# A change to a kernel

A Trainium2 kernel in Tile. Each change is traced through the code before it is run; then its result is given, and at the end why.

## The inputs

From the reference program:

~~~python
D_MODEL = 1024
BATCH = 1
SEQ = 512
DEPTH = 2
N_EVEN = (DEPTH + 1) // 2
N_ODD = DEPTH // 2
M_WIDTH = D_MODEL // 2
M_HEADS = 4
M_HEAD_DIM = M_WIDTH // M_HEADS
M_CONV = 4
QKV_BLOCK = 4
M_CHUNK = 64
S_WIDTH = D_MODEL // 2
S_GROUP = 16
S_GROUPS = S_WIDTH // S_GROUP
S_STATE = 64
DT_MIN = 1e-3
DT_MAX = 1e-1
IN_EVEN = 2 * M_WIDTH + S_WIDTH
MIX_EVEN = M_WIDTH + S_WIDTH
H_EXPAND = 128
H_HEADS = D_MODEL // H_EXPAND
H_WIDTH = H_HEADS * H_EXPAND
H_CHUNK = 64
IN_ODD = 4 * H_WIDTH
D_FF = -(-8 * D_MODEL // (3 * 256)) * 256
EPS = 1e-6
GRID_W = 64
CHUNK = 128
Q_BLOCK = 128
N_HEADS = 8
N_KV_HEADS = 2
HEAD_DIM = 64
GQA_GROUP = N_HEADS // N_KV_HEADS
ATTN_WIDTH = N_HEADS * HEAD_DIM
KV_WIDTH = N_KV_HEADS * HEAD_DIM
SG_HEADS = 8
SG_HEAD_DIM = 64
SG_WIDTH = SG_HEADS * SG_HEAD_DIM
MIX_WIDTH = ATTN_WIDTH + SG_WIDTH
IN_WIDTH = ATTN_WIDTH + 2 * KV_WIDTH + 2 * SG_WIDTH
D_FF_2 = 2816
CONV_W = 3
ROPE_THETA = 10000.0
_drawn_inputs = setup_inputs
def setup_inputs(seed=0):
    out = dict(first_inputs(seed))
    for name, value in second_inputs(seed + 1).items():
        if name != "x":
            out[name + "_2"] = value
    return out
def setup_inputs(seed=0):
    import zlib
    import numpy as np
    out = dict(_drawn_inputs(seed))
    spreads = {}
    factors = {'ab_conv_b': 3.871,
     'ab_a_re': 8.0,
     'ab_b_glu': 8.0,
     'c_lb_raw': 7.497,
     'q_norm_g_2': 7.096,
     'k_norm_g_2': 7.112,
     'sg_norm_g_2': 6.507,
     'sg_b_2': 3.343,
     'conv_b_2': 5.971}
    for name, (base, spread) in spreads.items():
        noise = np.random.default_rng([zlib.crc32(name.encode()), seed]).standard_normal(out[name].shape)
        drawn = base * np.exp(spread * noise) if base else spread * noise
        out[name] = __import__('jax').numpy.asarray(drawn.astype(out[name].dtype))
    for name, factor in factors.items():
        out[name] = (out[name] * factor).astype(out[name].dtype)
    return out
~~~

## The kernel

This version passes the check below. Parts that the changes do not touch are left out, as marked.

~~~python
from contextlib import ExitStack, nullcontext
import numpy as np
import concourse.bass as bass
import concourse.tile as tile
from concourse import mybir
from concourse._compat import with_exitstack
F32 = mybir.dt.float32
F32R = mybir.dt.float32r
AF = mybir.ActivationFunctionType
ALU = mybir.AluOpType
AX = mybir.AxisListType
PSUM = bass.MemoryType.PSUM
L = 512
D = 1024
KD = 8
# ... lines 16 to 19 left out
def _constants():
# ... lines 21 to 28 left out
    inv = 1.0 / (10000.0 ** (np.arange(0, 32, 2, dtype=np.float32) / np.float32(32.0)))
# ... lines 30 to 34 left out
    for nm, a in (("cos", cos), ("sin", sin)):
        parts[nm] = a.reshape(NT, 128, 64).transpose(1, 0, 2).reshape(128, NT * 64).astype(np.float32)
    off, cols = {}, 0
    for nm, a in parts.items():
# ... lines 39 to 96 left out
        for nm, a in v:
# ... lines 98 to 101 left out
def tile_blocks(ctx: ExitStack, tc: tile.TileContext, A: dict, P: dict, off: dict, cst: bass.AP, out: bass.AP, phases=None, taps=None):
    nc = tc.nc
    V, S, G, T, Q = nc.vector, nc.scalar, nc.gpsimd, nc.tensor, nc.sync
# ... lines 105 to 111 left out
    def act(out, in_, func=AF.Copy, scale=1.0, bias=None, accum=None):
        kw = {}
        if bias is not None:
            kw["bias"] = bias
        if accum is not None:
            kw["accum_out"] = accum
        S.activation(out=out, in_=in_, func=func, scale=scale, **kw)
    def tt(out, a, b, op=ALU.mult, eng=None):
        return (eng or V).tensor_tensor(out=out, in0=a, in1=b, op=op)
    def stt(out, a, s, b, op0=ALU.mult, op1=ALU.add):
        return V.scalar_tensor_tensor(out=out, in0=a, scalar=s, in1=b, op0=op0, op1=op1)
    def ts(out, a, s1, op0=ALU.mult, s2=None, op1=None, eng=None):
        kw = {"op1": op1} if op1 is not None else {}
        (eng or V).tensor_scalar(out=out, in0=a, scalar1=s1, scalar2=s2, op0=op0, **kw)
    const = ctx.enter_context(tc.tile_pool(name="const", bufs=1))
    resid = ctx.enter_context(tc.tile_pool(name="resid", bufs=1))
    raw_p = ctx.enter_context(tc.tile_pool(name="raw", bufs=3))
    w_p = ctx.enter_context(tc.tile_pool(name="w", bufs=3))
    ev = ctx.enter_context(tc.tile_pool(name="ev", bufs=2))
    sm = ctx.enter_context(tc.tile_pool(name="sm", bufs=2))
    mm_p = ctx.enter_context(tc.tile_pool(name="mm", bufs=4, space=PSUM))
    aux_p = ctx.enter_context(tc.tile_pool(name="aux", bufs=3, space=PSUM))
# ... lines 134 to 137 left out
    def chain_tile():
        return aux_p.tile([128, 512], F32, tag="chain", name="chain", bufs=1)
    def cpart(nm):
        o, n = _OFF[nm]
# ... lines 142 to 149 left out
        G.tensor_tensor(out=out, in0=in_, in1=mhalf[:, 0:in_.shape[1]], op=ALU.pow)
    vec = const.tile([128, P["vec"].shape[1]], F32, name="vec")
    cols = {}
    for nm, (k, c, n) in off.items():
        if k == "vec":
            cols[nm] = [vec[:, c + i:c + i + 1] for i in range(n)]
    def vpart(nm):
        _, c, n = off[nm]
        return vec[:, c:c + n]
    fetched = {}
    def fetch_w(W, k0, nk, c0, nco):
        n = nk * nco
        raw = raw_p.tile([128, 1024], F32, tag="raw", name="raw")
        Q.dma_start(
            out=raw[:, 0:n].rearrange("p (k m) -> p k m", k=nk),
            in_=W[k0 * 128:(k0 + nk) * 128, c0:c0 + nco].rearrange("(k p) m -> p k m", p=128),
        )
        return raw
    def load_w(W, k0, nk, c0, nco):
        n = nk * nco
        raw = fetched.pop((k0, nk, c0, nco), None) or fetch_w(W, k0, nk, c0, nco)
# ... lines 171 to 173 left out
        tt(wl[:, 0:n], raw[:, 0:n], wh[:, 0:n].bitcast(F32), ALU.subtract)
        return tuple(t[:, 0:n].rearrange("p (k m) -> p k m", k=nk) for t in (wh, wl))
    def split(hi, lo, x, g):
        act(hi, x, scale=g)
        return stt(lo, x, g, hi.bitcast(F32), ALU.mult, ALU.subtract)
    def proj_fm(*a, **kw):
        for _ in proj_steps(*a, **kw):
            pass
    def proj_steps(specs, xh, xl, K, outer_first=True, kfirst=0, first_tile=None):
        groups = []
        i = 0
        while i < len(specs):
            n = 2 if (i == 0 and outer_first) else 1
            groups.append(specs[i:i + n])
            i += n
        for gi, grp in enumerate(groups):
            ps = [[(first_tile if first_tile and gi == 0 else mm_tile)() for _ in range(2)] for _ in grp]
            done = 0
            for k0 in list(range(kfirst, K, 4)) + list(range(0, kfirst, 4)):
                nk = min(4, K - k0)
                ws = [load_w(W, k0, nk, c0, 256) for W, c0, _ in grp]
                if len(grp) > 1:
                    for k in range(nk):
                        for ci, (wh, wl) in enumerate(ws):
# ... lines 198 to 207 left out
            for ci, (_, _, evict) in enumerate(grp):
# ... lines 209 to 211 left out
    def proj_fine(specs, xh, xl, K):
        loads = [(W, k0, min(4, K - k0), c0, 256) for W, c0, _ in specs for k0 in range(0, K, 4)]
        ahead = [load_w(*loads[0])]
        for W, c0, evict in specs:
            ps = [mm_tile() for _ in range(2)]
            for k0 in range(0, K, 4):
                nk = min(4, K - k0)
                loads.pop(0)
                if loads:
                    ahead.append(load_w(*loads[0]))
                wh, wl = ahead.pop(0)
                for m in range(2):
                    for k in range(nk):
                        passes(ps[m], wh, wl, k, m, xh[k0 + k], xl[k0 + k], k0 + k == 0, k0 + k == K - 1)
                        if k0 + k == K - 1:
                            evict(m, ps[m])
                        yield
    def passes(ps, wh, wl, k, m, xh, xl, first, last):
        h, l = wh[:, k, m * 128:(m + 1) * 128], wl[:, k, m * 128:(m + 1) * 128]
        T.matmul(ps, h, xh, start=first, stop=False)
        T.matmul(ps, h, xl, start=False, stop=False)
        T.matmul(ps, l, xh, start=False, stop=last)
    FULL = slice(0, 512)
    HALF = (slice(0, 256), slice(256, 512))
    def halves(loads, fetch, products, after=None, begin=None):
# ... lines 237 to 239 left out
        def run(h):
            order = loads if h == 0 else loads[-3:] + loads[:-3]
            for n, key in enumerate(order):
                ws = get(key)
                if n + 1 < len(order):
                    kept[order[n + 1]] = get(order[n + 1])
                elif h == 1 and after:
                    after()
                if h == 0 and n >= len(order) - 3:
                    held[key] = ws
                yield from products(h, key, ws, order)
# ... lines 251 to 254 left out
    def fm_halves(specs, xh, xl, K, tiles, late=None, **kw):
        loads = [(0, k0) for k0 in range(0, K, 4)] if len(specs) == 1 else TWO
        def products(h, key, ws, order):
            i, k0 = key
            nk = min(4, K - k0)
            mine = [k for c, k in order if c == i]
            for m in range(2):
# ... lines 262 to 265 left out
                if k0 == mine[-1]:
                    if late is None:
                        specs[i][2](m, o, HALF[h], key == order[-1])
                    else:
                        late.append((specs[i][2], m, o, HALF[h]))
# ... lines 271 to 273 left out
    ENGINES = {T.engine}
    def weave(gen, plan):
        for i, _ in enumerate(gen):
            for f in plan.get(i, ()):
                f()
    def proj_last(specs, n, xh, xl, K, b):
        proj_fm(specs[:-n], xh, xl, K, outer_first=False)
        tiles = [[mm_tile() for _ in range(2)] for _ in range(n)][::-1]
        with tc.manual_schedule(engines=ENGINES):
# ... lines 283 to 294 left out
    def proj_first(specs, b):
        tiles = [[mm_tile() for _ in range(2)] for _ in range(2)]
        if b.swap:
            tiles.reverse()
        late = []
        with tc.manual_schedule(engines=ENGINES):
            first, second = fm_halves(specs[:2], b.xh, b.xl, KD, tiles, late, begin=b.begin)
            weave(first, first_plan(b))
            plan = second_plan(b)
            plan[5] = [lambda: flush(late, 4)]
            weave(second, plan)
            flush(late, 4)
        proj_fm(specs[2:], b.xh, b.xl, KD, outer_first=False, first_tile=aux_tile)
    def flush(late, n):
        for f, *a in late[:n]:
            f(*a)
        del late[:n]
    def proj_tm(W, c0, nco, xh, xl, K, evict, b=None):
        if b:
            late = []
            with tc.manual_schedule(engines=ENGINES):
                first, second = tm_halves(W, c0, nco, xh, xl, K, evict, late, begin=b.begin)
                weave(first, first_plan(b))
                plan = second_plan(b)
                plan[3].append(lambda: flush(late, 2))
                weave(second, plan)
                flush(late, 2)
        else:
            ps = [mm_tile() for _ in range(NT)]
            for _ in tm_steps(W, c0, nco, xh, xl, K, ps, range(NT), evict):
                pass
    def tm_halves(W, c0, nco, xh, xl, K, evict, late=None, **kw):
        ps = [mm_tile() for _ in range(NT)]
        step = 1024 // nco
        def products(h, k0, ws, order):
            for tb in (2 * h, 2 * h + 1):
                o = ps[tb][:, 0:nco]
                for k in range(step):
                    tm_passes(o, *ws, k, xh[k0 + k], xl[k0 + k], tb, k0 == order[0] and k == 0, k0 == order[-1] and k == step - 1)
                if k0 == order[-1]:
                    if late is None:
                        evict(tb, o)
                    else:
                        late.append((evict, tb, o))
                yield
        return halves(list(range(0, K, step)), lambda k0: load_w(W, k0, step, c0, nco), products, **kw)
    def tm_fine(W, c0, nco, xh, xl, K, evict):
        ps = [mm_tile() for _ in range(NT)]
        step = 1024 // nco
        ahead = load_w(W, 0, step, c0, nco)
        for k0 in range(0, K, step):
            ws = ahead
            if k0 + step < K:
                ahead = load_w(W, k0 + step, step, c0, nco)
# ... lines 349 to 355 left out
    def fm_pair(specs, xh, xl, halves_k):
        ps = [[mm_tile() for _ in range(2)] for _ in specs]
        loads = [(i, k0) for k0 in halves_k for i in range(2)]
        ahead = [load_w(specs[i][0], k0, 4, specs[i][1], 256) for i, k0 in loads[:2]]
        for n in range(0, len(loads), 2):
            ws, ahead = ahead, []
            for k in range(4):
# ... lines 363 to 368 left out
                if k == 1 and n + 2 < len(loads):
                    ahead.append(load_w(specs[loads[n + 2][0]][0], loads[n + 2][1], 4, specs[loads[n + 2][0]][1], 256))
                if k == 3 and n + 2 < len(loads):
                    ahead.append(load_w(specs[loads[n + 3][0]][0], loads[n + 3][1], 4, specs[loads[n + 3][0]][1], 256))
                yield
    def tm_passes(o, wh, wl, k, xh, xl, tb, first, last):
        sl = slice(tb * 128, (tb + 1) * 128)
        T.matmul(o, xh[:, sl], wh[:, k, :], start=first, stop=False)
        T.matmul(o, xl[:, sl], wh[:, k, :], start=False, stop=False)
        T.matmul(o, xh[:, sl], wl[:, k, :], start=False, stop=last)
    def tm_steps(W, c0, nco, xh, xl, K, ps, tbs, evict):
        step = 1024 // nco
        for k0 in range(0, K, step):
            nk = min(step, K - k0)
            wh, wl = load_w(W, k0, nk, c0, nco)
# ... lines 384 to 393 left out
    def acc_sq(acc, j, src, sl=FULL, last=False):
        if j == 0:
            act(acc[:, sl], src, AF.Square)
        else:
            n = sl.stop - sl.start
            sq = ev.tile([128, 512], F32, tag="sq", name="sq")
            act(sq[:, 0:n], src, AF.Square)
            tt(acc[:, sl], acc[:, sl], sq[:, 0:n], ALU.add, eng=V if last else G)
    def col_stats(acc, n, r=None, tbs=range(NT)):
        ps = aux_tile()
        c = slice(tbs[0], tbs[-1] + 1)
        for tb in tbs:
            T.matmul(ps[:, tb:tb + 1], acc[:, tb * 128:(tb + 1) * 128], ones, start=True, stop=True)
        ms = sm.tile([128, NT], F32, tag="ms", name="ms")
        ts(ms[:, c], ps[:, c], 1.0 / n, ALU.mult, EPS, ALU.add)
        if r is None:
            r = sm.tile([128, NT], F32, tag="rcol", name="rcol")
        pow_mhalf(r[:, c], ms[:, c])
        return r
    def bcast_psum(r, tbs=range(NT)):
        ps = aux_tile()
        for tb in tbs:
            T.matmul(ps[:, tb * 128:(tb + 1) * 128], r[:, tb:tb + 1].to_broadcast([128, 128]), ident, start=True, stop=True)
        return ps
    def bcast_rows(r):
        ps = bcast_psum(r)
        rb = ev.tile([128, 512], F32, tag="rb", name="rb", bufs=1)
        V.tensor_copy(out=rb, in_=ps)
        return rb
    xT = [resid.tile([128, 512], F32, name=f"x{j}") for j in range(KD)]
    def xs_tiles():
        return (
            [resid.tile([128, 512], F32R, tag=f"xh{j}", name=f"xh{j}") for j in range(KD)],
            [resid.tile([128, 512], F32R, tag=f"xl{j}", name=f"xl{j}") for j in range(KD)],
        )
    def acc_tile():
        return ev.tile([128, 512], F32, tag="acc", name="acc", bufs=1)
    def pre_norm(g, update=None):
        xh, xl = xs_tiles()
        acc = acc_tile()
        for j in range(KD):
            src = (update(j) if update else None) or xT[j]
            split(xh[j], xl[j], src, g[j])
            acc_sq(acc, j, src)
        return xh, xl, col_stats(acc, D)
    class Bound:
        def __init__(self, mix, g, gn, rows, first=None):
            self.mix, self.g, self.gn, self.first = mix, g, gn, first
            self.acc = ev.tile([128, 512], F32, tag="accm", name="accm", bufs=1)
            self.accx = acc_tile()
            self.rm = sm.tile([128, NT], F32, tag="rm", name="rm")
            self.r = sm.tile([128, NT], F32, tag="rcol", name="rcol")
            self.rb = ev.tile([128, 512], F32, tag="rb", name="rb", bufs=1) if rows else None
# ... lines 447 to 451 left out
        def evict(self, j):
            def f(m, ps, sl=FULL, late=False):
                with tc.high_priority(400) if late else nullcontext():
                    acc_sq(self.acc, j + m, ps, sl, last=late)
                    act(self.mix[j + m][:, sl], ps, scale=self.g[j + m])
            return f
        def post(self, h):
            with tc.high_priority(400):
                col_stats(self.acc, D, self.rm, (2 * h, 2 * h + 1))
        def rows(self, h):
            ps = bcast_psum(self.rm, (2 * h, 2 * h + 1))
            self.rbm = ev.tile([128, 256], F32, tag="rbm", name="rbm")
            with tc.high_priority(400):
                self.prev = V.tensor_copy(out=self.rbm, in_=ps[:, HALF[h]])
        def update(self, h, lo, hi):
# ... lines 467 to 469 left out
            for j in range(lo, hi):
                with tc.issue_after(self.prev.ins):
                    if j < KD:
                        mix, x = self.mix[j][:, sl], xT[j][:, sl]
# ... lines 474 to 479 left out
                        act(self.xh[j][:, sl], x, scale=self.gn[j])
                    if j >= 2:
                        j -= 2
                        self.prev = stt(self.xl[j][:, sl], xT[j][:, sl], self.gn[j], self.xh[j][:, sl].bitcast(F32), ALU.mult, ALU.subtract)
        def squares(self, h, lo, hi):
            for j in range(lo, hi):
                acc_sq(self.accx, j, xT[j][:, HALF[h]], HALF[h])
        def pre(self, h):
            col_stats(self.accx, D, self.r, (2 * h, 2 * h + 1))
        def pre_rows(self, h):
            if self.rb is not None:
                ps = bcast_psum(self.r, (2 * h, 2 * h + 1))
                V.tensor_copy(out=self.rb[:, HALF[h]], in_=ps[:, HALF[h]])
    def ffn_first(layer, bound, gn, rows, nxt):
        with tc.tile_pool(name=f"ffa{layer}", bufs=1) as gp, tc.tile_pool(name=f"fft{layer}", bufs=2) as tp:
            rb = bound.rb
# ... lines 496 to 498 left out
            def ev1(c):
                def f(m, ps, sl=FULL):
                    t = silu.get(c + m)
                    if t is None:
                        t = silu[c + m] = tp.tile([128, 512], F32, tag="t1", name="t1")
                    tt(t[:, sl], ps, rb[:, sl])
                    act(t[:, sl], t[:, sl], AF.Silu)
                return f
            def ev3(c):
                def f(m, ps, sl=FULL):
                    i = c + m
                    t = tp.tile([128, 512], F32, tag="t3", name="t3")[:, sl]
                    tt(t, ps, rb[:, sl])
                    tt(t, t, silu[i][:, sl])
                    act(gh[i][:, sl], t)
                    tt(gl[i][:, sl], t, gh[i][:, sl].bitcast(F32), ALU.subtract)
# ... lines 515 to 521 left out
            mix += [gp.tile([128, 512], F32, name=f"mix{j}") for j in range(4, KD)]
            bound = Bound(mix, cols["norm_g"][(layer * 4 + 3) * 8:(layer * 4 + 4) * 8], gn, rows, nxt)
            proj_last([(W2, j * 128, bound.evict(j)) for j in range(0, KD, 2)], 1, gh, gl, FF, bound)
        return bound
    def ffn_second(layer, last):
        xh, xl, rcol = pre_norm(cols["ffn_norm_g_2"][layer * 8:(layer + 1) * 8])
        with tc.tile_pool(name=f"fb{layer}", bufs=1) as gp, tc.tile_pool(name=f"fbt{layer}", bufs=2) as tp:
            rb = bcast_rows(rcol)
# ... lines 530 to 538 left out
            def conv(ch, ps):
                buf = cbuf[nxt[0] % len(cbuf)]
                nxt[0] += 1
                tt(buf[:, 1:513], ps, rb)
                w = [cw[(layer * 3 + i) * 44 + ch] for i in range(3)]
                y = tp.tile([128, 512], F32, tag="y", name="y")
                act(y, buf[:, 1:513], AF.Identity, scale=w[1], bias=cb[layer * 44 + ch])
                stt(y, buf[:, 0:512], w[0], y)
                stt(y, buf[:, 2:514], w[2], y)
# ... lines 548 to 555 left out
            def evu(c):
                def f(m, ps):
# ... lines 558 to 561 left out
                    tt(gl[i], y, gh[i].bitcast(F32), ALU.subtract)
                return f
            W = A["w_up_2"][layer]
            specs = []
            for c in range(0, FF, 2):
                specs += [(W, c * 128, evg(c)), (W, (FF + c) * 128, evu(c))]
            proj_fm(specs, xh, xl, KD)
            Wd = A["w_down_2"][layer]
            def add(j):
                def f(m, ps, sl=FULL, _=None):
                    x = xT[j + m][:, sl]
                    tt(x, x, ps, ALU.add)
                    if last:
                        Q.dma_start(out=out[(j + m) * 128:(j + m + 1) * 128, sl], in_=x)
                return f
            specs = [(Wd, j * 128, add(j)) for j in range(0, KD, 2)]
            if not last:
                proj_fm(specs, gh, gl, FF, outer_first=False)
            else:
                proj_fm(specs[:-1], gh, gl, FF, outer_first=False)
                with tc.manual_schedule(engines=ENGINES):
                    for half in fm_halves(specs[-1:], gh, gl, FF, [[mm_tile() for _ in range(2)]]):
                        weave(half, {})
    def mixer_ab(scr_u):
        W = A["ab_w_in"][0]
        with tc.tile_pool(name="ab", bufs=1) as mp, tc.tile_pool(name="abt", bufs=2) as tp:
            def slot(i, shape, nm, dt=F32):
                return mp.tile(shape, dt, tag=f"s{i}", name=nm)
            def tmp(tag="ta", dt=F32):
                return tp.tile([128, 512], dt, tag=tag, name=tag)
            s5a = mp.tile([128, P["s5a"].shape[1]], F32, name="s5a")
            s5b = slot(7, [128, 2048], "s5b")
            def spart(nm):
                k, c, n = off[nm]
                return (s5a if k == "s5a" else s5b)[:, c:c + n]
            def fetch(c, k0):
                fetched[k0, 4, 1024 + c * 128, 256] = fetch_w(W, k0, 4, 1024 + c * 128, 256)
            ng = 64
            Q.dma_start(out=vec[:, 0:ng], in_=P["vec"][:, 0:ng])
            fetch(0, 0)
            for j in range(4):
                Q.dma_start(out=xT[j], in_=A["x"][j])
            Q.dma_start(out=s5a, in_=P["s5a"])
            fetch(0, 4)
            for j in range(4, KD):
                Q.dma_start(out=xT[j], in_=A["x"][j])
            fetch(2, 0)
            Q.dma_start(out=vec[:, ng:], in_=P["vec"][:, ng:])
            xh, xl = xs_tiles()
            accx = acc_tile()
# ... lines 612 to 621 stand in the diff
            bre, bim, cre, cim = (spart(n).rearrange("p (j q) -> p j q", q=16) for n in ("bre", "bim", "cre", "cim"))
            def block_diag(out, nm, eng=None):
                wr = vpart(nm).rearrange("p (m e) -> p m e", m=4)
                for m in range(4):
                    tt(out[:, m].rearrange("p (n e) -> p n e", e=4), blk4.rearrange("p (n e) -> p n e", e=4),
                       wr[:, m:m + 1, :].to_broadcast([128, 32, 4]), eng=eng)
            sel = mp.tile([128, 8], F32, name="sel")
            tt(sel, ident[:, 0:8], ident[:, 32:40], ALU.add, eng=G)
            tt(sel, sel, ident[:, 64:72], ALU.add, eng=G)
            tt(sel, sel, ident[:, 96:104], ALU.add, eng=G)
            wif = vpart("ab_w_if").rearrange("p (k g) -> p k g", k=12)
            bif = vpart("ab_b_if")
            ts(wif[:, 4:8], wif[:, 4:8], float(np.float32(128 ** -0.5)), eng=G)
            wg = ev.tile([128, 2, 4, 32], F32, tag="rbm", name="wg")
            G.memset(wg, 0.0)
            psg = chain_tile()
            for i, nm in enumerate(("ab_wq", "ab_wk", "ab_wv")):
                bdT = tmp("tb").rearrange("p (m e) -> p m e", m=4)
                block_diag(bdT, nm + "T", G)
                for m in range(4):
                    T.matmul(psg[:, (i * 4 + m) * 8:(i * 4 + m + 1) * 8], bdT[:, m], wif[:, i * 4 + m, :], start=True, stop=True)
            pg = psg[:, 0:96].rearrange("p (i m g) -> p i m g", i=3, m=4)
            wgk = mp.tile([128, 4, 8], F32, name="wgk")
# ... lines 645 to 711 stand in the diff
                    tt(t.rearrange("p (s c) -> p c s", s=8), ps.rearrange("p (c s) -> p c s", s=8), rb.rearrange("p (c s) -> p c s", s=8))
                    Q.dma_start(out=scr_u[c + mi], in_=t)
                return f
            xm = slot(3, [128, 4, 516], "xm")
            V.memset(xm[:, :, 0:3], 0.0)
            def ev_xm(c):
                def f(mi, ps):
                    tt(xm[:, c + mi, 3:515], ps, rb)
                return f
            def ev_zm(c):
                def f(mi, ps):
# ... lines 723 to 729 stand in the diff
                if q_first:
                    sh = [128, 8, 16, n]
                    av, bv = a.rearrange("p j (q t) -> p j q t", t=1), b.rearrange("p j (q t) -> p j q t", q=1)
                else:
                    sh = [128, 8, n, 16]
                    av, bv = a.rearrange("p j (t q) -> p j t q", t=1), b.rearrange("p j (t q) -> p j t q", q=1)
                tt(o, av.to_broadcast(sh), bv.to_broadcast(sh), eng=eng)
            def end_state_tables():
                bbr, bbi, b1, b2 = (s5b[:, 1024 + i * 256:1280 + i * 256].rearrange("p (j q) -> p j q", q=16) for i in range(4))
                g16r, g16i = (b_(c.rearrange("p (j a) -> p j a", a=1), 16) for c in (gr, gi))
                cmul(V, bbr, bbi, bre, bim, g16r, g16i, b1, b2)
                for hj, eng in enumerate((V, G)):
                    js = slice(hj * 8, hj * 8 + 8)
                    pr, pi = par[:, js, 1:9], pai[:, js, 1:9]
                    t = slot(8 + hj, [128, 8, 16, 8], "tz")
                    outer(eng, zr[:, js], bbr[:, js], pr, 8, True)
                    outer(eng, t, bbi[:, js], pi, 8, True)
                    tt(zr[:, js], zr[:, js], t, ALU.subtract, eng=eng)
                    outer(eng, zi[:, js], bbr[:, js], pi, 8, True)
                    outer(eng, t, bbi[:, js], pr, 8, True)
                    tt(zi[:, js], zi[:, js], t, ALU.add, eng=eng)
            def start_state_tables():
                tc_ = slot(8, [128, 8, 9, 16], "tc")
                for hj in range(2):
                    js = slice(hj * 8, hj * 8 + 8)
                    outer(V, cr[:, js], cre[:, js], pcr[:, js], 9, False)
                    outer(V, tc_, cim[:, js], pci[:, js], 9, False)
                    tt(cr[:, js], cr[:, js], tc_, ALU.subtract)
                    outer(V, ci[:, js], cre[:, js], pci[:, js], 9, False)
                    outer(V, tc_, cim[:, js], pcr[:, js], 9, False)
                    stt(ci[:, js], ci[:, js], -1.0, tc_, ALU.mult, ALU.subtract)
            def end_transpose(b4):
                for i, z in enumerate((zr, zi)):
                    ps = aux_tile()
                    for jj in range(4):
                        T.transpose(ps[:, jj * 128:(jj + 1) * 128], z[:, b4 * 4 + jj].rearrange("p q s -> p (q s)"), ident)
                    t = tmp("ta" if i == 0 else "tb")
                    act(t, ps)
                    zT[b4, i] = t
            def end_states(b4):
                ps = aux_tile()
                pv = ps.rearrange("p (i j c) -> p i j c", i=2, j=4)
                for i in range(2):
                    t = zT.pop((b4, i))
                    for jj in range(4):
                        for g2 in range(2):
                            T.matmul(pv[g2 * 64:(g2 + 1) * 64, i, jj, :],
                                     t[:, jj * 128 + g2 * 64:jj * 128 + (g2 + 1) * 64],
                                     U[:, (b4 * 4 + jj) * 2 + g2, :], start=True, stop=True)
                act(X[:, :, b4 * 4:b4 * 4 + 4, :], pv)
            def scan():
                Xv = X.rearrange("p i j (b r) -> p i j b r", r=8)
                a8s = mp.tile([128, 2, 16], F32, name="a8s")
                ts(a8s[:, 0], pwi[:, :, 1], -1.0, eng=G)
                G.tensor_copy(out=a8s[:, 1], in_=pwi[:, :, 1])
                sh = [128, 2, 16, 8]
                A8r = pwr[:, :, 1:2].rearrange("p (i j) b -> p i j b", i=1).to_broadcast(sh)
                A8i = a8s.rearrange("p i (j b) -> p i j b", b=1).to_broadcast(sh)
                sct = ev.tile([128, 512], F32, tag="sq", name="sct")
# ... lines 789 to 794 left out
                cy = ev.tile([128, 2, 16, 8], F32, tag="rbm", name="cy")
                G.memset(cy[:, :, :, 0], 0.0)
                w1, w2 = t[:, :, :, 0], u[:, :, :, 0]
                p8s = mp.tile([128, 2, 16], F32, name="p8s")
                ts(p8s[:, 0], pwi[:, :, 8], -1.0, eng=G)
                G.tensor_copy(out=p8s[:, 1], in_=pwi[:, :, 8])
                p8r = pwr[:, :, 8:9].rearrange("p j i -> p i j").to_broadcast([128, 2, 16])
# ... lines 802 to 806 left out
                for hj in range(2):
                    js = slice(hj * 8, hj * 8 + 8)
                    for i in range(2):
# ... lines 810 to 812 left out
                        cyr, cyi = (cy[:, c, js].rearrange("p j (b a) -> p j b a", a=1).to_broadcast([128, 8, 8, 8]) for c in range(2))
                        pr, pi = (w[:, js, 0:8].rearrange("p j (a r) -> p j a r", a=1).to_broadcast([128, 8, 8, 8])
                                  for w in ((pwr, pwi) if i == 0 else (pwi, pwr)))
                        tt(o, cyr, pr)
                        tt(t, cyi, pi, eng=G)
                        tt(o, o, t, ALU.subtract if i == 0 else ALU.add)
                        tt(o[:, :, :, 1:8], o[:, :, :, 1:8], Xv[:, i, js, :, 0:7], ALU.add)
            def conv(m):
                cw, cb = cols["ab_conv_w"], cols["ab_conv_b"]
                t = tmp()
                act(t, xm[:, m, 3:515], AF.Identity, scale=cw[12 + m], bias=cb[m])
                for kk in range(3):
                    stt(t, xm[:, m, kk:kk + 512], cw[kk * 4 + m], t)
                act(xc[:, m], t, AF.Silu)
            def responses(b4):
                hs = hsl[b4 // 2]
                pp = aux_tile()
                for jj in range(4):
                    j = b4 * 4 + jj
                    for z, c_, first in ((zr, cr, True), (zi, ci, False)):
                        for g2 in range(2):
                            sl = slice(g2 * 64, (g2 + 1) * 64)
                            T.matmul(pp[g2 * 64:g2 * 64 + 16, jj * 128:(jj + 1) * 128], z[sl, j, :, 7],
                                     c_[sl, j, 0:8].rearrange("p a b -> p (a b)"), start=first, stop=not first)
                for g2 in range(2):
                    sl = slice(g2 * 64, g2 * 64 + 16)
                    act(hs[sl, (b4 % 2) * 4:(b4 % 2) * 4 + 4].rearrange("p g a b -> p (g a b)"), pp[sl, :])
            def toeplitz(hj):
                hs = hsl[hj]
                dT = spart("dT")
                dd = tmp("tb")[:, 0:128].rearrange("p (g q) -> p g q", q=16)
                for g2 in range(2):
                    sl = slice(g2 * 64, g2 * 64 + 16)
                    tt(dd[sl], ident[sl, g2 * 64:g2 * 64 + 16].rearrange("p (a q) -> p a q", a=1).to_broadcast([16, 8, 16]),
                       dT[sl, hj * 8:hj * 8 + 8].rearrange("p (g a) -> p g a", a=1).to_broadcast([16, 8, 16]))
# ... lines 848 to 851 left out
            def queries_keys(m):
# ... lines 853 to 857 left out
                act(kk_[m], ps, scale=float(np.float32(128 ** -0.5)))
# ... lines 859 to 863 left out
            def head_decay(h):
                mb = chain_tile()
                T.matmul(mb, ident[0:4, h:h + 1].to_broadcast([4, 128]), mr, start=True, stop=True)
                if h % 2:
                    wt = slot(3, [128, 1280], "wt")
                    Ws = [wt[:, o:o + 512 - sb * 128] for sb, o in enumerate((0, 512, 896, 1152))]
                else:
                    Ws = [resid.tile([128, 512 - sb * 128], F32, tag=f"xl{4 + sb}", name=f"wt{sb}") for sb in range(NT)]
                for sb in range(NT):
# ... lines 873 to 875 left out
                    ts(w[:, 0:128], mb[:, s0:s0 + 128], cc[:, sb, h:h + 1], ALU.add, 0.0, ALU.min)
                    act(w[:, 0:128], w[:, 0:128], AF.Exp)
                    if n > 128:
                        act(w[:, 128:n], mb[:, s0 + 128:512], AF.Exp, bias=cc[:, sb, h:h + 1])
# ... lines 880 to 890 left out
            def head_b(h):
# ... lines 892 to 894 left out
                for tb in range(NT):
# ... lines 896 to 898 left out
                    nums.append(o)
# ... lines 900 to 908 left out
                V.reciprocal(out=rd, in_=rd)
                tt(t, rd, rd)
                tt(t, t, mv[:, :, 1])
                ts(t, t, EPS, ALU.add)
                pow_mhalf(t, t)
                tt(sc_, t, rd)
                stt(sh, mv[:, :, 0], -1.0, sc_, ALU.mult, ALU.mult)
                hn = tmp("tb")
                for tb in range(NT):
                    ts(hn[:, tb * 128:(tb + 1) * 128], nums[tb][:, 0:128], sc_[:, tb:tb + 1], ALU.mult, sh[:, tb:tb + 1], ALU.add)
                live[h] = hn
            def head_c(h):
# ... lines 921 to 925 left out
                act(o, xc[:, h], scale=cols["ab_skip"][h])
                stt(o, pp, cols["ab_mh_gain"][h], o)
                tt(o, o, sz[:, h])
                act(mh[h], o)
                tt(ml[h], o, mh[h].bitcast(F32), ALU.subtract)
            def ssm_out(b4):
                pp = aux_tile()
                for jj in range(4):
# ... lines 934 to 937 left out
                    for i, c_ in enumerate((cr, ci)):
                        for g2 in range(2):
                            sl = slice(g2 * 64, (g2 + 1) * 64)
                            T.matmul(o[sl], Xp[i, j // 8][sl, j % 8, :], c_[sl, j, 1:9].rearrange("p a b -> p (a b)"), start=False, stop=i == 1)
                act(ys[:, :, b4 * 4:b4 * 4 + 4].rearrange("p s j q -> p j s q"), pp.rearrange("p (j s q) -> p j s q", j=4, s=8))
            def ssm_fm(hj):
# ... lines 944 to 949 left out
                for m in (hj * 2, hj * 2 + 1):
                    act(yh[:, m], yf[:, m])
                    tt(yl[:, m], yf[:, m], yh[:, m].bitcast(F32), ALU.subtract)
            def ev_glu(c):
                def f(mi, ps):
# ... lines 955 to 961 left out
                    tt(ml[4 + m].rearrange("p (c s) -> p s c", s=8), zv, hv.bitcast(F32), ALU.subtract)
                return f
            zT, live, Xp = {}, {}, {}
            with tc.manual_schedule(engines={T.engine}):
                for _ in proj_fine([(W, c * 128, ev_xm(c)) for c in (0, 2)], xh, xl, KD):
# ... lines 967 to 971 left out
                pc = ev.tile([128, 3, 16, 9], F32, tag="sq", name="pc")
                pcr, pci, pwr = (pc[:, i] for i in range(3))
                for t in range(9):
                    act(pcr[:, :, t], par[:, :, 8 - t])
                    act(pci[:, :, t], pai[:, :, 8 - t])
                with tc.issue_after(last_split.ins):
                    end_state_tables()
                    start_state_tables()
                pwi = mp.tile([128, 16, 9], F32, name="pwi")
                G.memset(pwr[:, :, 0], 1.0)
                G.memset(pwi[:, :, 0], 0.0)
                G.tensor_copy(out=pwr[:, :, 1], in_=par[:, :, 0])
                G.tensor_copy(out=pwi[:, :, 1], in_=pai[:, :, 0])
                powers(G, pwr, pwi, lambda lo, hi: slice(lo, hi))
                sz = slot(7, [128, 4, 512], "sz")
                zm = proj_fine([(W, 512 + c * 128, ev_zm(c)) for c in (0, 2)], xh, xl, KD)
                def fill(gen, n):
                    for _ in range(n):
                        next(gen, None)
# ... lines 991 to 1005 left out
                for hj in range(2):
                    hsl[hj] = mp.tile([128, 8, 8, 16], F32, tag="hs", name=f"hs{hj}")
# ... lines 1008 to 1011 left out
                    if hj == 0:
                        ps = chain_tile()
                        for i, src in enumerate((xc[:, :, :], xm[:, :, 3:515])):
# ... lines 1015 to 1019 left out
                for i, nm in enumerate(("ab_wq", "ab_wk", "ab_wv")):
                    block_diag(bd[:, i], nm)
# ... lines 1022 to 1025 left out
                ga = mp.tile([128, NT, 8], F32, name="ga")
                tt(ga, ps[:, 0:32].rearrange("p (t g) -> p t g", t=NT), bif.rearrange("p (a g) -> p a g", a=1).to_broadcast([128, NT, 8]), ALU.add)
                gf = ga[:, :, 4:8]
                lf, le, lw, lg = (mp.tile([128, NT, 4], F32, name=nm) for nm in ("lf", "le", "lw", "lg"))
                act(le, gf, AF.Abs)
                act(le, le, AF.Exp, scale=-1.0)
                ts(lw, le, 1.0, ALU.add)
                act(lg, lw, AF.Ln)
                ts(lw, lw, -1.0, ALU.add)
                tt(le, le, lw, ALU.subtract)
                tt(lg, lg, le, ALU.add)
                ts(lf, gf, 0.0, ALU.min)
                tt(lf, lf, lg, ALU.subtract)
                fr, mr = (ev.tile([4, 512], F32, tag=t, name=nm, bufs=1) for t, nm in (("accm", "fr"), ("acc", "mr")))
# ... lines 1040 to 1049 left out
                V.tensor_tensor_scan(out=fr, data0=ones[0:4].to_broadcast([4, 512]), data1=ps[0:4, :], initial=0.0, op0=ALU.mult, op1=ALU.add)
                tt(cr4, cr4, fr, ALU.subtract)
# ... lines 1052 to 1054 left out
                ts(mr, mr, -1.0)
# ... lines 1056 to 1066 left out
                cc = mp.tile([128, NT, 4], F32, name="cc")
                em = mp.tile([128, NT, 4], F32, name="em")
                V.tensor_copy(out=cc.rearrange("p a b -> p (a b)"), in_=ps[:, 0:16])
                act(em.rearrange("p a b -> p (a b)"), ps[:, 16:32], AF.Exp, scale=-1.0)
# ... lines 1071 to 1100 left out
                m23, mh4, ml4 = (slot(i, [128, 4, 512], nm, F32R) for i, nm in ((1, "m23"), (3, "mh4"), (2, "ml4")))
# ... lines 1102 to 1104 left out
                glu = proj_fine([(A["ab_w_glu"][0], c * 128, ev_glu(c)) for c in (0, 2)],
# ... lines 1106 to 1110 left out
            mix = [mixa[j // 4][:, j % 4] for j in range(KD)]
            bound = Bound(mix, cols["norm_g"][8:16], cols["norm_g"][16:24], True, (A["ffn_w3"][0], 0, 4, 0, 256))
            proj_last([(A["ab_w_out"][0], j * 128, bound.evict(j)) for j in range(0, KD, 2)], 2, mh, ml, KD, bound)
        return bound
    def hgrn(bound):
        W = A["c_w_in"][0]
        with tc.tile_pool(name="hg", bufs=1) as hp, tc.tile_pool(name="hgt", bufs=2) as tp:
            rb, rcol = bound.rb, bound.r
# ... lines 1119 to 1128 left out
            tt(e0, e0, m, ALU.subtract)
            tt(e1, e1, m, ALU.subtract)
            act(lbc[:, 0:2], lbc[:, 0:2], AF.Exp)
            tt(sm2, e0, e1, ALU.add)
            V.reciprocal(out=sm2, in_=sm2)
# ... lines 1134 to 1136 left out
            tt(lb, lb, p0, ALU.subtract)
            ts(oml, lb, -1.0, ALU.mult, 1.0, ALU.add)
# ... lines 1139 to 1143 left out
            def ev_f(c):
                def f(mi, ps, sl=FULL):
                    j = c + mi
                    k, b = kk[j][:, sl], bb[j][:, sl]
                    tt(k, ps, rb[:, sl])
                    act(k, k, AF.Sigmoid)
                    ts(b, k, oml[:, j:j + 1], ALU.mult, lb[:, j:j + 1], ALU.add)
                    ts(k, b, -1.0, ALU.mult, 1.0, ALU.add)
                return f
            def ev_q(c):
                def f(mi, ps):
                    j = c + mi
                    tt(qq[j], ps, rb)
# ... lines 1157 to 1160 left out
            def decay(j):
                act(bb[j], bb[j], AF.Ln)
                V.tensor_tensor_scan(out=bb[j], data0=rst, data1=bb[j], initial=0.0, op0=ALU.mult, op1=ALU.add)
            def ev_i(half):
                def f(tb, ps):
                    act(vt[tb][:, half * 512:(half + 1) * 512], ps, scale=rcol[:, tb:tb + 1])
                return f
            def ev_g(half):
                def f(tb, ps):
                    act(gt[tb][:, half * 512:(half + 1) * 512], ps, AF.Silu, scale=rcol[:, tb:tb + 1])
# ... lines 1171 to 1176 left out
            def prepare(j):
# ... lines 1178 to 1181 left out
                act(dec, bl.rearrange("p c s -> p (c s)"), AF.Exp)
                dd = tp.tile([128, 512], F32, tag="ta", name="ta")
                tt(c8(dd), bl.to_broadcast([128, 8, 64]), c8(b), ALU.subtract)
                qi = tp.tile([128, 512], F32, tag="qi", name="qi")
                act(qi, b, AF.Exp)
                qa = tp.tile([128, 512], F32, tag="qa", name="qa")
                act(qa, dd, AF.Exp, scale=-1.0)
                act(dd, dd, AF.Exp)
# ... lines 1190 to 1194 left out
            def scores(j):
# ... lines 1196 to 1204 left out
                with tc.high_priority(400):
                    tt(k2[:, :, 0, :], k2[:, :, 0, :], d2[:, :, 1, :].to_broadcast([128, NT, 64]))
                pT = tp.tile([128, NT, 128], F32, tag="pT", name="pT")
                tt(pT, sc.rearrange("p (u t) -> p u t", u=NT),
                   causal.rearrange("p (a t) -> p a t", a=1).to_broadcast([128, NT, 128]))
                tt(q2[:, :, 1, :], q2[:, :, 1, :], d2[:, :, 0, :].to_broadcast([128, NT, 64]))
# ... lines 1211 to 1239 left out
            def values(j):
# ... lines 1241 to 1249 left out
                sq = ev.tile([128, 512], F32, tag="sq", name="sq")
# ... lines 1251 to 1277 left out
            with tc.manual_schedule(engines=ENGINES):
                now = 0.0
                for gen, d in ((tm_fine(W, 2560, 512, xh, xl, KD, ev_i(1)), 1.28), (fq(0), 0.64), (fq(2), 0.64), (fq(4), 0.64), (fq(6), 0.64),
                               (tm_fine(W, 3072, 512, xh, xl, KD, ev_g(0)), 1.28), (tm_fine(W, 3584, 512, xh, xl, KD, ev_g(1)), 1.28)):
                    for _ in gen:
                        now += d
                        while events and events[0][0] <= now:
                            _, _, f, j = events.pop(0)
# ... lines 1286 to 1307 left out
    def attention(layer, bound=None):
        if bound is None:
            xh, xl, rcol = pre_norm(cols["attn_norm_g_2"][layer * 8:(layer + 1) * 8])
        else:
            xh, xl, rcol = bound.xh, bound.xl, bound.r
        W = A["w_in_2"][layer]
        with tc.tile_pool(name=f"at{layer}", bufs=1) as ap, tc.tile_pool(name=f"att{layer}", bufs=2) as tp:
# ... lines 1315 to 1344 left out
            def head_rms(src, n, dst, nm):
                sq = tp.tile([128, 512], F32, tag="p", name="hsq", bufs=6)
# ... lines 1347 to 1443 left out
            def values(n):
# ... lines 1445 to 1453 left out
                if p == 3:
                    act(oT[:, :, qb * 128:(qb + 1) * 128], po.rearrange("p (a b) -> p a b", a=4))
                    sq = ev.tile([128, 4, 128], F32, tag="sq", name="sq")
# ... lines 1457 to 1466 left out
            def act_square(tb):
                sq = ev.tile([128, 512], F32, tag="sq", name="sq")
# ... lines 1469 to 1499 left out
            order = [(p + g2 * 4, qb) for qb in range(NT) for p in range(4) for g2 in range(2)]
# ... lines 1501 to 1613 left out
def build(nc, x):
    arrays, A, P = {}, {}, {}
    for name, a in _big(x).items():
        a = np.ascontiguousarray(a)
        arrays[f"in_{name}"] = a
        A[name] = nc.dram_tensor(f"in_{name}", a.shape, mybir.dt.from_np(a.dtype), kind="ExternalInput").ap()
# ... lines 1620 to 1635 left out
~~~

## The check

Each version is built for the chip and then run in the instruction-level simulator with its race detector on. The run must end, and the outputs must be finite and agree with the reference within bounds. A version can fail by a data race, a semaphore race, a deadlock, NaN or inf, wrong values, a read of memory that it has not written, or a refusal by the build. The simulator fills memory that was never written with NaN and refuses most reads of bytes that still belong to an earlier tile. Tile gives a tile its slot at its first write; tiles of one tag take their slots in the order in which the code first writes them, while other ready work may be reordered; a deadlock over slots is found when the kernel is built.

## Change 1, to the kernel above

~~~diff
--- before.py
+++ after.py
@@ -612,10 +612,17 @@
             with tc.high_priority(400):
                 for j in range(KD):
                     split(xh[j], xl[j], xT[j], cols["norm_g"][j])
-                    acc_sq(accx, j, xT[j], last=True)
-                ps = bcast_psum(col_stats(accx, D))
-                rb = ev.tile([128, 512], F32, tag="rb", name="rb", bufs=1)
-                last_split = V.tensor_copy(out=rb, in_=ps)
+                    if j % 2:
+                        sq = ev.tile([128, 512], F32, tag="sq", name="sq")
+                        tt(sq, xT[j], xT[j], eng=G)
+                        last_split = tt(accx, accx, sq, ALU.add)
+                    else:
+                        acc_sq(accx, j, xT[j], last=True)
+            rb = ev.tile([128, 512], F32, tag="rb", name="rb", bufs=1)
+            def stats_rows():
+                nonlocal last_split
+                with tc.high_priority(400):
+                    last_split = V.tensor_copy(out=rb, in_=bcast_psum(rcol))
             Q.dma_start(out=s5b[:, 0:1024], in_=P["s5b"])
             blk4 = mp.tile([128, 128], F32, name="blk4")
             Q.dma_start(out=blk4, in_=cpart("blk4"))
@@ -645,67 +652,68 @@
             V.tensor_copy(out=wgk, in_=pg[:, 1])
             tt(wg[:, 0, :, 0:8], pg[:, 0], wgk, ALU.add)
             V.tensor_copy(out=wg[:, 1, :, 0:8], in_=pg[:, 2])
-            sm16 = mp.tile([128, 12, 16], F32, name="sm16")
-            nsm = [0]
-            def col16():
-                nsm[0] += 1
-                return sm16[:, nsm[0] - 1]
-            def cmul(eng, o_r, o_i, xr, xi, yr, yi, t, u):
-                tt(t, xr, yr, eng=eng)
-                tt(u, xi, yi, eng=eng)
-                tt(o_r, t, u, ALU.subtract, eng=eng)
-                tt(t, xr, yi, eng=eng)
-                tt(u, xi, yr, eng=eng)
-                tt(o_i, t, u, ALU.add, eng=eng)
-            are, aim, ldt = spart("are"), spart("aim"), spart("ldt")
-            dt = col16()
-            act(dt, ldt, AF.Exp)
-            mag, th, k, r, s1, s2, cs = (col16() for _ in range(7))
-            tt(mag, are, dt)
-            act(mag, mag, AF.Exp)
-            tt(th, aim, dt)
-            magic = 12582912.0
-            ts(k, th, float(np.float32(1 / (2 * np.pi))), ALU.mult)
-            ts(k, k, magic, ALU.add)
-            ts(k, k, magic, ALU.subtract)
-            stt(r, k, -6.28125, th)
-            stt(r, k, -1.93500518798828125e-3, r)
-            stt(r, k, -3.0199159819567e-7, r)
-            ts(r, r, 3.1415925, ALU.min, -3.1415925, ALU.max)
-            act(s1, r, AF.Sin)
-            act(s2, r, AF.Sin, scale=0.5)
-            tt(cs, s2, s2)
-            ts(cs, cs, -2.0, ALU.mult, 1.0, ALU.add)
-            par, pai = (mp.tile([128, 16, 9], F32, name=nm) for nm in ("par", "pai"))
-            V.memset(par[:, :, 8], 1.0)
-            V.memset(pai[:, :, 8], 0.0)
-            ar, ai = par[:, :, 7], pai[:, :, 7]
-            tt(ar, mag, cs)
-            tt(ai, mag, s1)
-            def b_(c, n):
-                return c.to_broadcast([128, 16, n])
-            pt1, pt2 = (mp.tile([128, 16, 4], F32, name=nm) for nm in ("pt1", "pt2"))
-            def powers(eng, pr, pi, order):
-                for t in (1, 2, 4):
-                    cmul(eng, pr[:, :, order(t + 1, 2 * t + 1)], pi[:, :, order(t + 1, 2 * t + 1)],
-                         pr[:, :, order(1, t + 1)], pi[:, :, order(1, t + 1)],
-                         b_(pr[:, :, order(t, t + 1)], t), b_(pi[:, :, order(t, t + 1)], t), pt1[:, :, 0:t], pt2[:, :, 0:t])
-            powers(V, par, pai, lambda lo, hi: slice(9 - hi, 9 - lo))
-            am1, inv, gr, gi = (col16() for _ in range(4))
-            t1, t2 = k, r
-            ts(am1, ar, -1.0, ALU.add)
-            tt(inv, are, are)
-            tt(t1, aim, aim)
-            tt(inv, inv, t1, ALU.add)
-            V.reciprocal(out=inv, in_=inv)
-            tt(t1, am1, are)
-            tt(t2, ai, aim)
-            tt(gr, t1, t2, ALU.add)
-            tt(gr, gr, inv)
-            tt(t1, ai, are)
-            tt(t2, am1, aim)
-            tt(gi, t1, t2, ALU.subtract)
-            tt(gi, gi, inv)
+            with tc.issue_after(last_split.ins):
+                sm16 = mp.tile([128, 12, 16], F32, name="sm16")
+                nsm = [0]
+                def col16():
+                    nsm[0] += 1
+                    return sm16[:, nsm[0] - 1]
+                def cmul(eng, o_r, o_i, xr, xi, yr, yi, t, u):
+                    tt(t, xr, yr, eng=eng)
+                    tt(u, xi, yi, eng=eng)
+                    tt(o_r, t, u, ALU.subtract, eng=eng)
+                    tt(t, xr, yi, eng=eng)
+                    tt(u, xi, yr, eng=eng)
+                    tt(o_i, t, u, ALU.add, eng=eng)
+                are, aim, ldt = spart("are"), spart("aim"), spart("ldt")
+                dt = col16()
+                act(dt, ldt, AF.Exp)
+                mag, th, k, r, s1, s2, cs = (col16() for _ in range(7))
+                tt(mag, are, dt)
+                act(mag, mag, AF.Exp)
+                tt(th, aim, dt)
+                magic = 12582912.0
+                ts(k, th, float(np.float32(1 / (2 * np.pi))), ALU.mult)
+                ts(k, k, magic, ALU.add)
+                ts(k, k, magic, ALU.subtract)
+                stt(r, k, -6.28125, th)
+                stt(r, k, -1.93500518798828125e-3, r)
+                stt(r, k, -3.0199159819567e-7, r)
+                ts(r, r, 3.1415925, ALU.min, -3.1415925, ALU.max)
+                act(s1, r, AF.Sin)
+                act(s2, r, AF.Sin, scale=0.5)
+                tt(cs, s2, s2)
+                ts(cs, cs, -2.0, ALU.mult, 1.0, ALU.add)
+                par, pai = (mp.tile([128, 16, 9], F32, name=nm) for nm in ("par", "pai"))
+                V.memset(par[:, :, 8], 1.0)
+                V.memset(pai[:, :, 8], 0.0)
+                ar, ai = par[:, :, 7], pai[:, :, 7]
+                tt(ar, mag, cs)
+                tt(ai, mag, s1)
+                def b_(c, n):
+                    return c.to_broadcast([128, 16, n])
+                pt1, pt2 = (mp.tile([128, 16, 4], F32, name=nm) for nm in ("pt1", "pt2"))
+                def powers(eng, pr, pi, order):
+                    for t in (1, 2, 4):
+                        cmul(eng, pr[:, :, order(t + 1, 2 * t + 1)], pi[:, :, order(t + 1, 2 * t + 1)],
+                             pr[:, :, order(1, t + 1)], pi[:, :, order(1, t + 1)],
+                             b_(pr[:, :, order(t, t + 1)], t), b_(pi[:, :, order(t, t + 1)], t), pt1[:, :, 0:t], pt2[:, :, 0:t])
+                powers(V, par, pai, lambda lo, hi: slice(9 - hi, 9 - lo))
+                am1, inv, gr, gi = (col16() for _ in range(4))
+                t1, t2 = k, r
+                ts(am1, ar, -1.0, ALU.add)
+                tt(inv, are, are)
+                tt(t1, aim, aim)
+                tt(inv, inv, t1, ALU.add)
+                V.reciprocal(out=inv, in_=inv)
+                tt(t1, am1, are)
+                tt(t2, ai, aim)
+                tt(gr, t1, t2, ALU.add)
+                tt(gr, gr, inv)
+                tt(t1, ai, are)
+                tt(t2, am1, aim)
+                tt(gi, t1, t2, ALU.subtract)
+                tt(gi, gi, inv)
             def ev_us(c):
                 def f(mi, ps):
                     t = tmp()
@@ -723,7 +731,15 @@
                     tt(sz[:, c + mi], ps, rb)
                     act(sz[:, c + mi], sz[:, c + mi], AF.Silu)
                 return f
-            proj_fm([(W, 1024 + c * 128, ev_us(c)) for c in (0, 2)], xh, xl, KD, outer_first=False)
+            with tc.manual_schedule(engines=ENGINES):
+                late = []
+                gen = proj_fine([(W, 1024, lambda *a: late.append((ev_us(0), *a))), (W, 1024 + 256, ev_us(2))], xh, xl, KD)
+                for i, _ in enumerate(gen):
+                    if i == 16:
+                        rcol = col_stats(accx, D)
+                    if i == 21:
+                        stats_rows()
+                        flush(late, 2)
             U = slot(10, [128, 32, 64], "U")
             Q.dma_start(out=U, in_=scr_u.rearrange("m (g q) (s c) -> (q s) (m g) c", q=16, s=8))
             def outer(eng, o, a, b, n, q_first):
~~~

### Trace

1. The hunks, in order.
 - Hunk 1: odd `j` squares move to GpSimd into an `ev` tile of tag `sq`. `last_split` becomes the odd-`j` `tt` on `accx`. `col_stats`, the broadcast and the copy into `rb` leave this place, and `stats_rows` is defined.
 - Hunk 2: the S5 scalar preparation (`sm16`, `par`, `pai`, `pt1`, `pt2`) is indented under `tc.issue_after(last_split.ins)`.
 - Hunk 3: `proj_fm` over two `ev_us` specs becomes `proj_fine` under `manual_schedule`. Statistics are issued at `i == 16`; the rows and the two deferred evictions at `i == 21`. It touches tags `mm`, aux, `ms`, `rcol`, `rb`, `ta`, and `scr_u`.

2. Squares, by hand.
 - `j=0`: `acc_sq` does `act(acc[:, sl], src, AF.Square)`, which initialises all 512 columns of `accx`.
 - `j=1`: GpSimd writes `sq = x1*x1`, then Vector adds it to `accx`.
 - `j=2`: `acc_sq` allocates its own `sq`, ScalarE squares, and `last=True` selects Vector for the add.
 - `j=7`: GpSimd square, Vector add, and `last_split` is that add.
 All eight squares enter once. The operands are fp32 SBUF tiles, so GpSimd meets no PSUM. Both inputs of the Vector add span 128 partitions from partition 0, so their start quadrants agree.

3. Can tag `sq` with two slots wedge? First writes follow the code: j1 GpSimd, j2 ScalarE, j3 GpSimd, up to j7 GpSimd. The tile of j3 needs the slot of j1, whose only reader is the Vector add for j1. That add needs the ScalarE write of j0 and the GpSimd write of j1. The tile of j7 needs j5's add, which needs the adds before it. Every edge points to a smaller `j`, so no cycle forms. The accesses are to tracked tiles, so the cross-engine handovers receive waits.

4. Does `last_split` carry `.ins`? The helper is `return (eng or V).tensor_tensor(...)`, so the builder's result is kept, just as `stt` returns one that `update` uses through `self.prev.ins`. The name is bound in the body of `mixer_ab`, so `nonlocal last_split` has a binding to reach. The last loop trip is odd, so the binding exists before hunk 2.

5. Hunk 2 holds the same instructions. The block adds NoSync edges only to Vector instructions, placing each after the add for `j=7`. Does that add depend on anything inside the block? It reads `accx` and `sq`, and their chain is `xT` loads, squares and adds. None of these reads `sm16`, `par` or `pai`. `wgk` and the `wg` writes stand before the block and get no edge. ScalarE's `act(dt, ldt, AF.Exp)` is on another engine and gets none. No cycle.
 A `with` statement opens no Python scope, so `cmul`, `b_`, `powers`, `par`, `pai`, `gr` and `gi` remain visible to `end_state_tables` and the later `powers(G, ...)`. The arithmetic is line for line the same.

6. `proj_fine` counts. Each spec yields 2 (`k0`) × 2 (`m`) × 4 (`k`) = 16 times.
 - Spec 0: `k0=0`, `m=0` gives i 0–3; `m=1` gives 4–7; `k0=4`, `m=0` gives 8–11; `m=1` gives 12–15. Evictions occur where `k0 + k == 7`, at i 11 and i 15, and both are appended to `late`.
 - Spec 1 gives 16–31, with evictions at 27 and 31.
 At `i == 21` `late` therefore holds exactly two entries, so `flush(late, 2)` empties it. Each entry is `(ev_us(0), m, ps)`, and `f(*a)` calls `f(mi, ps)` with two arguments, matching the signature.

7. Is `rb` read before it is written? `ev_us(0)` runs in the flush directly after `stats_rows()`, whose `tensor_copy(out=rb, ...)` writes all 512 columns. `ev_us(2)` first runs at i 27. `ev_xm` and `ev_zm` are called later still. The `rb` tile is made early, but a slot is bound at first write, so the early `ev.tile` call reserves nothing. `rcol`, read as a free variable of `stats_rows`, is bound at `i == 16`, five trips earlier.

8. Statistics contents. `col_stats(accx, D)` uses `range(NT)`, so the slice is 0:4 and all four columns of `ps`, `ms` and `r` are written. `bcast_psum(rcol)` writes four blocks of 128 columns, exactly the 512 that the copy reads. Each matmul is its own group with start and stop, so clearing bits elsewhere in the bank is harmless: the Trainium skill's PSUM page says `first_mm` clears bits, not data. Both are in aux tiles, separate from the `mm` groups still open at i 16 and 21; live tiles do not share a bank, so neither group loses its bits.

9. PSUM slots. `mm` has 4 buffers. Spec 0 takes two at i 0 and i 4, spec 1 two at i 16 and i 20. Deferring spec 0's evictions past those writes therefore waits for nothing: four tiles suffice. The next `proj_fine` for `ev_xm` takes the slots of spec 0, whose readers were flushed at 21. The aux pool has three buffers and each statistics tile is read and released. The body of `mm_tile` is left out, yet the declared pool has `bufs=4`, and the `proj_tm` path takes four at once.

10. TensorE order under the manual schedule. Could TensorE block at i 16 on something that needs a later matmul? Its operand `accx` needs only step 3. At i 21 the broadcast needs `r`: aux result, Vector `ts`, GpSimd `pow`. None of these needs matmuls 22–31. The evictions of spec 0 need `rb`, which needs matmuls already traced. The GpSimd work for `psg` precedes the manual block and reads `vec` and constants, not this projection. No backward edge is found.

11. Weights. `fetch(0,0)`, `fetch(0,4)` and `fetch(2,0)` store keys with columns 1024, 1024, 1280. `proj_fine` loads (0,1024), (4,1024), (0,1280), (4,1280): the first three pop the stored tiles, in write order. The fourth needs a raw slot, freed once the first load's conversion reads it. One load of lookahead keeps two weight pairs live, within `bufs=3`. The allocating lines 171–173 are left out, but the same generator runs for `ev_xm`.

12. Remaining outputs. Four `ta` tiles are written in order mi 0, 1 of spec 0 then of spec 1, each stored to `scr_u[c + mi]`, indices 0–3, and the `U` load follows in the code. After the block `last_split` is the `rb` copy, so the later `issue_after` orders the tables behind it as before. The removed local `ps` is reassigned at `ps = chain_tile()` before the printed later reads.

13. Weighing. No fault emerges. The riskiest new access is the read of `rb` by deferred evictions; it closes at `stats_rows()` standing before `flush(late, 2)`. The other risk, a slot cycle, closes on four `mm` buffers for four tiles. What remains uncertain is scheduling around omitted helper lines. The forecast is that it passes.

Verdict before the run: it passes the check (chance of passing: 87 in 100).

### Result

The version passed the check.

## Why change 1 passed

A near version read memory that it had not written, or went out of bounds:

~~~text
RuntimeError: Attempt to read data for sbuf tensor rb_177 (id: 47) accessed memory that's uninitialized
~~~

From that version to this one:

~~~diff
--- before.py
+++ after.py
@@ -733,10 +733,12 @@
                 return f
             with tc.manual_schedule(engines=ENGINES):
-                gen = proj_fine([(W, 1024 + c * 128, ev_us(c)) for c in (0, 2)], xh, xl, KD)
+                late = []
+                gen = proj_fine([(W, 1024, lambda *a: late.append((ev_us(0), *a))), (W, 1024 + 256, ev_us(2))], xh, xl, KD)
                 for i, _ in enumerate(gen):
-                    if i == 15:
+                    if i == 16:
                         rcol = col_stats(accx, D)
-                    if i == 19:
+                    if i == 21:
                         stats_rows()
+                        flush(late, 2)
             U = slot(10, [128, 32, 64], "U")
             Q.dma_start(out=U, in_=scr_u.rearrange("m (g q) (s c) -> (q s) (m g) c", q=16, s=8))
~~~

The place most likely to break is the read of `rb` in `ev_us`. Its write, `V.tensor_copy(out=rb, in_=bcast_psum(rcol))`, now sits in `stats_rows`, which runs inside the loop over `gen`. In `proj_fine`, `evict(m, ps[m])` runs before the `yield`, so spec 0 evicts on trips 11 and 15 and spec 1 on trips 27 and 31.

The near version passed `ev_us(0)` directly and called `stats_rows()` at `i == 19`. Its first two evictions, on trips 11 and 15, therefore read `rb` ahead of its only write. The message, an uninitialized read of `rb_177`, names the tile but no instruction; the reader is likely the `tt` in `ev_us`.

In the passing version `lambda *a: late.append((ev_us(0), *a))` only stores these two calls. At `i == 21` `stats_rows()` comes first and `flush(late, 2)` after it. `ev_us(2)` first runs on trip 27. Every reader thus follows the write in traced order, which is the order from which Tile derives dependencies (a rule of the tool and the code).

Holding the evictions back costs no PSUM slot: spec 0 and spec 1 write two `mm` tiles each, and `mm_p` has `bufs=4`. The line `rcol = col_stats(accx, D)` at `i == 16` binds what `stats_rows` reads.

The trace in hindsight. The forecast was right. Steps 6 and 7 decided it: two entries stand in `late` when trip 21 comes, and the copy into `rb` precedes both the flush and trip 27. Recounted, each spec yields 16 times, with evictions on trips 11, 15, 27 and 31. 

Step 9 depended on the omitted body of `mm_tile`, and step 11 on omitted lines of `load_w`. The pass settles, for the build and simulator, that no slot deadlock or refusal followed from either, and likewise the slot cycle weighed in step 3 and the TensorE order weighed in step 10. Behaviour on the chip was not run.

To carry over. When a statistics computation is moved into the middle of a stepped projection, count the trip of every eviction that reads its result, and check that each early one is deferred until after the write and that enough PSUM buffers hold the waiting tiles.
